# A change to a kernel

A Trainium2 kernel in Tile. Each change is traced through the code before it is run; then its result is given, and at the end why.

## The inputs

From the reference program:

~~~python
D_MODEL = 1024
BATCH = 1
SEQ = 512
DEPTH = 2
N_HEADS = 8
N_KV_HEADS = 2
HEAD_DIM = 64
ATTN_WIDTH = N_HEADS * HEAD_DIM
KV_WIDTH = N_KV_HEADS * HEAD_DIM
WINDOW = 128
BLOCK = 128
ROPE_DIM = HEAD_DIM // 4
ROPE_THETA = 500000.0
CONV_WIDTH = D_MODEL - ATTN_WIDTH
CONV_K = 3
MIX_WIDTH = ATTN_WIDTH + CONV_WIDTH
IN_WIDTH = ATTN_WIDTH + 2 * KV_WIDTH + 3 * CONV_WIDTH
SPLITS = (ATTN_WIDTH, ATTN_WIDTH + KV_WIDTH, ATTN_WIDTH + 2 * KV_WIDTH,
          ATTN_WIDTH + 2 * KV_WIDTH + CONV_WIDTH, ATTN_WIDTH + 2 * KV_WIDTH + 2 * CONV_WIDTH)
N_EXPERT_GROUPS = 4
EXPERTS_PER_GROUP = 8
N_EXPERTS = N_EXPERT_GROUPS * EXPERTS_PER_GROUP
TOP_K = 2
D_EXPERT = 512
MOE_BLOCK = 256
EPS = 1e-6
NEG_INF = -1e30
kernel_name = "hymba_style_hybrid_encoder"
_drawn_inputs = setup_inputs
def setup_inputs(seed: int = 0) -> dict:
    key = jax.random.key(seed)
    ks = jax.random.split(key, 17)
    f32 = jnp.float32
    nrm = lambda k, shape, scale: jax.random.normal(k, shape, f32) * scale
    res_scale = (2.0 * DEPTH) ** -0.5
    return {
        "x": nrm(ks[0], (BATCH, SEQ, D_MODEL), 1.0),
        "norm_mix": 1.0 + nrm(ks[1], (DEPTH, D_MODEL), 0.02),
        "w_in": nrm(ks[2], (DEPTH, D_MODEL, IN_WIDTH), D_MODEL ** -0.5),
        "attn_sink": nrm(ks[3], (DEPTH, N_HEADS), 0.5),
        "conv_w": nrm(ks[4], (DEPTH, CONV_K, CONV_WIDTH), CONV_K ** -0.5),
        "norm_attn_out": 1.0 + nrm(ks[5], (DEPTH, ATTN_WIDTH), 0.02),
        "norm_conv_out": 1.0 + nrm(ks[6], (DEPTH, CONV_WIDTH), 0.02),
        "w_out": nrm(ks[7], (DEPTH, MIX_WIDTH, D_MODEL), MIX_WIDTH ** -0.5 * res_scale),
        "norm_ffn": 1.0 + nrm(ks[8], (DEPTH, D_MODEL), 0.02),
        "w_router_group": nrm(ks[9], (DEPTH, D_MODEL, N_EXPERT_GROUPS), D_MODEL ** -0.5),
        "b_router_group": nrm(ks[10], (DEPTH, N_EXPERT_GROUPS), 0.01),
        "w_router_expert": nrm(ks[11], (DEPTH, D_MODEL, N_EXPERTS), D_MODEL ** -0.5),
        "b_router_expert": nrm(ks[12], (DEPTH, N_EXPERTS), 0.01),
        "w_expert_gate": nrm(ks[13], (DEPTH, N_EXPERTS, D_MODEL, D_EXPERT), D_MODEL ** -0.5),
        "w_expert_up": nrm(ks[14], (DEPTH, N_EXPERTS, D_MODEL, D_EXPERT), D_MODEL ** -0.5),
        "w_expert_down": nrm(ks[15], (DEPTH, N_EXPERTS, D_EXPERT, D_MODEL), D_EXPERT ** -0.5 * res_scale),
        "norm_final": 1.0 + nrm(ks[16], (D_MODEL,), 0.02),
    }
def setup_inputs(seed=0):
    import zlib
    import numpy as np
    out = dict(_drawn_inputs(seed))
    spreads = {}
    factors = {'attn_sink': 8.0,
     'norm_attn_out': 3.4,
     'norm_conv_out': 3.776,
     'norm_ffn': 2.805,
     'b_router_group': 5.68,
     'b_router_expert': 5.755,
     'norm_final': 2.864}
    for name, (base, spread) in spreads.items():
        noise = np.random.default_rng([zlib.crc32(name.encode()), seed]).standard_normal(out[name].shape)
        drawn = base * np.exp(spread * noise) if base else spread * noise
        out[name] = __import__('jax').numpy.asarray(drawn.astype(out[name].dtype))
    for name, factor in factors.items():
        out[name] = (out[name] * factor).astype(out[name].dtype)
    return out
~~~

## The kernel

This version passes the check below. Parts that the changes do not touch are left out, as marked.

~~~python
from contextlib import ExitStack
import numpy as np
import concourse.bass as bass
import concourse.tile as tile
from concourse import mybir
from concourse._compat import with_exitstack
F32 = mybir.dt.float32
F32R = mybir.dt.float32r
BF16 = mybir.dt.bfloat16
I32 = mybir.dt.int32
AF = mybir.ActivationFunctionType
OP = mybir.AluOpType
AX = mybir.AxisListType
P = 128
D = 1024
S = 512
NT = S // P
ND = D // P
DEPTH = 2
H = 8
HD = 64
E = 32
G = 4
EG = 8
DE = 512
NEG = -1e30
EPS = 1e-6
ROPE = 16
HALF = 8
FAR = 65536.0
PAIRS = [r + HALF if r < HALF else r - HALF if r < ROPE else r for r in range(32)]
STATIC = 4
BLOCKS = [
# ... lines 34 to 48 left out
NBLK = len(BLOCKS)
RANK, BASE, SLOTS, OFF, FIRST = [], [], [], [], []
for _b, _blk in enumerate(BLOCKS):
# ... lines 52 to 59 left out
    assert _o == P
assert sorted(RANK) == list(range(E)) and min(SLOTS) == 32 and RANK[:STATIC] == list(range(STATIC))
GROUPS = [(0, 1), (2,), (3, 4), (5, 6), (7, 8), (9, 10), (11, 12), (13,)]
GROUP_OF = {b: j for j, g in enumerate(GROUPS) for b in g}
WHOLE = 3
SUMS = {3: [0], 4: [1, 2], 5: [3, 4]}
MAXB = 32
NROW = 3 + 2 * E
def tiles_of(off, n):
    out = []
    while n:
        w = 128 if n >= 128 else 64 if n >= 64 else 32
        out.append((off, w))
        off, n = off + w, n - w
    return out
# ... lines 75 to 80 left out
C_N = _n
M_N = 2 * S + 3 * P
def shape_constants():
    c = np.zeros((P, C_N), np.float32)
    def put(name, v):
        a, b = _cols[name]
        c[:len(v), a:b] = v
# ... lines 88 to 101 left out
        sel[3 + n * E:3 + n * E + E, 2:] = np.eye(E)
    put("sel", sel)
    put("first", np.eye(E)[:1].T * np.ones((1, E)))
    put("rev", ones * (G - np.arange(G))[None, :])
    a, _ = _cols["rank"]
    c[:E, a] = RANK
    c[:E, a + 1] = force
    c[:E, a + 2] = SLOTS
    m = np.zeros((P, M_N), np.float32)
    pos = np.arange(S, dtype=np.float32)
    inv = np.float32(500000.0) ** (-np.arange(0, ROPE, 2, dtype=np.float32) / np.float32(ROPE))
    ang = pos[:, None] * inv[None, :].astype(np.float32)
    cos, sin = np.cos(ang).astype(np.float32), np.sin(ang).astype(np.float32)
    m[:, :S] = 1.0
    for b in (0, HD):
        for d in range(HALF):
            for r, sign in ((b + d, -1.0), (b + d + HALF, 1.0)):
                m[r, :S] = cos[:, d]
                m[r, S:2 * S] = sign * sin[:, d]
    qi, kj = np.arange(P)[:, None], np.arange(3 * P)[None, :]
    m[:, 2 * S:2 * S + 3 * P] = np.where(np.abs(kj - P - qi) <= P, 0.0, NEG)
    return np.concatenate([c, m], axis=1)
OSPLIT = [(kh, n, kk) for kh in (1, 0) for n in range(2) for kk in range(2)]
STEP = "P P K P S s T0 e T1 t1 n P R t0 w P P V v P P"
LATE = 1
PIN_MOE = NBLK
PINNED = "TG"
HEAD = ("T00 T01 T02 T03 T10 H00 T11 H01 T12 w0 H02 T13 H03 P00 T20 T30 H10 T21 T31 H11 T22 T32 H12 T23 T33 H13 w1 "
        "P01 c0 c1 c2 c3 P10 P11")
HEAD1 = ("f0 f1 f2 w0 T00 T10 H00 T01 T11 H01 f3 T02 T12 H02 T03 T13 H03 w1 P00 T20 T30 H10 T21 T31 H11 P10 "
         "T22 T32 H12 T23 T33 H13 c0 c1 c2 c3 P01 P11")
TURNS = ["BBCCDFBB", "BBBBCCBB"]
AHEAD = [2, 3]
BANKS = [["DF", "AA", "CC", "DF"], ["DF", "AA", "BB", "CC"]]
R_ATT, R_CNV, R_W, R_F, R_L = 0, 4, 8, 20, 28
N4 = 42
N2 = 6
KEEP_MIX, KEEP_OUT, KEEP_ROUTE, KEEP_FIRST, KEEP_SECOND, KEEP_PARTS, KEEP_LATE, KEEP_MOE = 28, 27, 5, 6, 8, 18, 20, 15
class Engine:
    def __init__(self, tc, engine):
        self.tc, self.engine, self.pinned = tc, engine, False
    def __getattr__(self, name):
        fn = getattr(self.engine, name)
        return (lambda *args, **kw: self.tc.keep_in_program_order(fn(*args, **kw))) if self.pinned else fn
@with_exitstack
def trunk(ctx, tc, x_d, norm_mix, w_in, attn_sink, conv_w, norm_attn_out, norm_conv_out, w_out,
          norm_ffn, w_rg, b_rg, w_re, b_re, w_gate, w_up, w_down, norm_final, consts, out, overflow=True):
    nc = tc.nc
    V, A, T, GP = (Engine(tc, e) for e in (nc.vector, nc.scalar, nc.tensor, nc.gpsimd))
    ctx.enter_context(tc.manual_schedule(engines={mybir.EngineType.SP}))
    fix = ctx.enter_context(tc.tile_pool(name="fix", bufs=1))
    t4p = ctx.enter_context(tc.tile_pool(name="t4", bufs=N4))
    t2p = ctx.enter_context(tc.tile_pool(name="t2", bufs=N2))
    smp = ctx.enter_context(tc.tile_pool(name="sm", bufs=1))
    psp = ctx.enter_context(tc.tile_pool(name="ps", bufs=2, space=bass.MemoryType.PSUM))
    def t4(shape, dt=F32):
        return t4p.tile(list(shape), dt, name="t4", tag="t4")
    def t2(shape, dt=F32):
        return t2p.tile(list(shape), dt, name="t2", tag="t2")
    def ps(tag, shape=(P, 512)):
        return psp.tile(list(shape), F32, name=tag, tag=tag, bufs=1 if tag in "DF" else 2)
    def small(name, shape, dt=F32, bufs=1):
        return smp.tile(list(shape), dt, name=name, tag=name, bufs=bufs)
    def f(ap):
        return ap.bitcast(F32)
    todo = []
    live = {}
    mem = {"held": 0, "keep": KEEP_MIX, "routed": -1, "experts": False}
    expert_of = {}
    def rows(w, n):
        return w.rearrange("(k p) c -> p k c", p=P)
    def load(key, shape, src, gate=-1):
        todo.append((key, shape, src, gate))
    FT = [("k", 4), ("v", 5), (("q", 0), 0)]
# ... lines 176 to 180 left out
        for n, (_, c) in enumerate(FT):
# ... lines 182 to 202 left out
    def expert(l, o):
        if (l, o) not in expert_of:
            expert_of[l, o] = nc.values_load(
                perm[l][o:o + 1, 0:1], engines=[mybir.EngineType.SP], min_val=0, max_val=E - 1,
                skip_runtime_bounds_check_because="a permutation of the experts' numbers")
        return expert_of[l, o]
    perm = {}
    def room(key):
        return max(mem["keep"], KEEP_MIX) if key[0] in ("in", "rope", "mask", "out") and mem["experts"] else mem["keep"]
    def pump(most=10 ** 6):
        while most and todo and mem["held"] < N4 - room(todo[-1][0]) and todo[-1][3] <= mem["routed"]:
            key, shape, src, _ = todo.pop()
            if isinstance(src, tuple):
                w, l, o, k0, k1 = src
                if o < STATIC:
                    src = w[l, o][k0:k1]
                else:
                    src = w[l][bass.ds(expert(l, o), 1), k0:k1, :].rearrange("o p f -> (o p) f")
                if len(shape) == 3:
                    src = src.rearrange("(p i) c -> p i c", i=2)
            t = t4(shape)
            nc.sync.dma_start(t[:, S:S + 3 * P] if key[0] == "mask" else t, src)
            live[key] = t
            mem["held"] += 1
            most -= 1
    def keep(n):
        mem["keep"] = n
        pump()
    def done(key):
        del live[key]
        mem["held"] -= 1
        pump()
    x = fix.tile([P, NT, D], F32, name="x")
    cst = fix.tile([P, C_N], F32, name="cst")
    nmix = DEPTH * ND
    npar = nmix + DEPTH * R_L
    par = t2([npar, P])
    sink = fix.tile([P, DEPTH, H], F32, name="sink")
    rb = fix.tile([P, DEPTH, G + E], F32, name="rb")
    wr = fix.tile([P, DEPTH, ND, G + E], F32, name="wr")
    def load_x(t):
        nc.sync.dma_start(x[:, t], x_d[0, t * P:(t + 1) * P, :])
    load_x(0)
    nc.sync.dma_start(cst[:, :P], consts[:, :P])
    nc.sync.dma_start(par[:nmix, :], norm_mix.rearrange("l (r p) -> (l r) p", p=P))
    load_x(1)
    pump(1)
    for t in range(2, NT):
        load_x(t)
    pump(5)
    nc.sync.dma_start(cst[:, P:], consts[:, P:C_N])
    gf = fix.tile([P, DEPTH, ND], F32, name="gf")
    for l in range(DEPTH):
        nc.sync.dma_start(gf[:, l].rearrange("p (c i) -> p c i", i=2), norm_ffn[l].rearrange("(c p i) -> p c i", p=P, i=2))
        b = nmix + l * R_L
        for src, o, n in ((norm_attn_out, R_ATT, 4), (norm_conv_out, R_CNV, 4), (norm_ffn, R_F, ND)):
            nc.sync.dma_start(par[b + o:b + o + n, :], src[l].rearrange("(r p) -> r p", p=P))
        nc.sync.dma_start(par[b + R_W:b + R_W + 12, :], conv_w[l].rearrange("t (r p) -> (t r) p", p=P))
    nc.sync.dma_start(sink, attn_sink[None].broadcast_to([P, DEPTH, H]))
    pump(6)
    nc.sync.dma_start(rb[:, :, :G], b_rg[None].broadcast_to([P, DEPTH, G]))
    nc.sync.dma_start(rb[:, :, G:], b_re[None].broadcast_to([P, DEPTH, E]))
    for l in range(DEPTH):
        nc.sync.dma_start(wr[:, l, :, :G], w_rg[l].rearrange("(k p) e -> p k e", p=P))
        nc.sync.dma_start(wr[:, l, :, G:], w_re[l].rearrange("(k p) e -> p k e", p=P))
    pump()
    def C(name):
        a, b = _cols[name]
        return cst[:, a:b]
    ident, iota = C("id"), C("iota")
    gx = fix.tile([P, DEPTH, ND], F32, name="gx")
    onesf = fix.tile([P, 1], F32, name="onesf")
    V.memset(onesf, 1.0 / 512)
    mhalf = fix.tile([P, 4], F32, name="mhalf")
    V.memset(mhalf, -0.5)
    onesb = fix.tile([P, P], BF16, name="onesb")
    V.memset(onesb, 1.0)
    manyb = fix.tile([P, E], BF16, name="manyb")
    V.memset(manyb, float(E))
    trib = fix.tile([P, P], BF16, name="trib")
    prm = fix.tile([P, npar], F32, name="prm")
    tr = fix.tile([P, NT, 2], F32, name="tr")
    def pin(*engines):
        for e in (V, A, T, GP):
            e.pinned = e in engines
    def late_parameters():
        was = [e for e in (V, A, T, GP) if e.pinned]
        pin(V, T)
        V.tensor_copy(trib, C("tri"))
        V.tensor_copy(tr[:, :, 0], C("tok"))
        pp = ps("F", (P, P))
        T.transpose(pp[:, :npar], par, ident[:npar, :npar])
        V.tensor_copy(prm, pp[:, :npar])
        pin(*was)
    def mixer_norms():
        pp = ps("F", (P, P))
        T.transpose(pp[:, :nmix], par[:nmix], ident[:nmix, :nmix])
        V.tensor_copy(gx.rearrange("p l k -> p (l k)"), pp[:, :nmix])
    def router_weights():
        for l in range(DEPTH):
            was = [e for e in (V, A, T, GP) if e.pinned]
            pin(V, *was)
            V.tensor_tensor(wr[:, l], wr[:, l], prm[:, nmix + l * R_L + R_F:nmix + l * R_L + R_F + ND, None].to_broadcast([P, ND, G + E]),
                            op=OP.mult)
            pin(*was)
    def transpose4(dst, srcs):
        for n, s in enumerate(srcs):
            T.transpose(dst[:, n * P:(n + 1) * P], s, ident)
    def rstd_of(mean, o, engine=GP):
        engine.tensor_scalar(o, mean, EPS, None, op0=OP.add)
        GP.tensor_tensor(o, o, mhalf[:, :o.shape[1]], op=OP.pow)
        return o
    def row_rstd(t, o=None):
        ss = small("ss", [P, 1], bufs=4)
        junk = t2([P, D], BF16)
        A.activation(junk, x[:, t], AF.Square, scale=D ** -0.5, accum_out=ss)
        return rstd_of(ss, small("rstd", [P, 1], bufs=8) if o is None else o)
    def halves_rstd(p):
        ss = small("ssh", [P, 2], bufs=4)
        for n in range(2):
            A.activation(t2([P, 512], BF16), p[n], AF.Square, scale=D ** -0.5, accum_out=ss[:, n:n + 1])
        o = small("rstd", [P, 1], bufs=8)
        GP.tensor_scalar(o, ss[:, 0:1], ss[:, 1:2], EPS, op0=OP.add, op1=OP.add)
        GP.tensor_tensor(o, o, mhalf[:, 0:1], op=OP.pow)
        return o
    def split(src, scale, hi, lo, engine=V):
        if scale is None:
            A.activation(hi, src, AF.Copy)
            engine.tensor_sub(lo, src, f(hi))
        else:
            A.activation(hi, src, AF.Copy, scale=scale)
            V.scalar_tensor_tensor(lo, src, scale, f(hi), op0=OP.mult, op1=OP.subtract)
    def chunk(t, k):
        c = k // 2
        return x[:, t, c * 256:(c + 1) * 256].rearrange("p (q i) -> p i q", i=2)[:, k % 2]
    wsp = {}
    def wsplit(l, n):
        hi, lo = t4([P, ND, P], F32R), t4([P, ND, P], F32R)
        split(live["in", l, n], None, hi, lo, GP if n < 2 and n + l else V)
        wsp[n] = (hi, lo)
        done(("in", l, n))
    def mixer(l, before):
        b0 = nmix + l * R_L
        g_att, g_cnv = prm[:, b0 + R_ATT:b0 + R_ATT + 4], prm[:, b0 + R_CNV:b0 + R_CNV + 4]
        cw = prm[:, b0 + R_W:b0 + R_W + 12].rearrange("p (t c) -> p t c", t=3)
        hhi, hlo = ([t4([P, 2, S], F32R) for _ in range(ND // 2)] for _ in range(2))
        pin(V, A, T)
        def proj(n, p, k0, k1, s=slice(0, S)):
            hi, lo = wsp[n]
            for k in range(k0, k1):
                a, b = hhi[k // 2][:, k % 2, s], hlo[k // 2][:, k % 2, s]
                T.matmul(p[:, s], hi[:, k], a, start=k == 0, stop=False)
                T.matmul(p[:, s], hi[:, k], b, start=False, stop=False)
                T.matmul(p[:, s], lo[:, k], a, start=False, stop=k == ND - 1)
        pp, hp = {}, {}
        rsv = small("rsv", [P, 3, NT])
        tags = list(TURNS[l])
        def stage(what, a, b):
            if what == "f":
                p = before(a)
                if p:
                    A.activation(x[:, a, :512], p[0], AF.Copy)
                    V.tensor_copy(x[:, a, 512:], p[1])
            elif what == "T":
                key = a // 2, b
                if key not in hp:
                    hp[key] = ps(tags.pop(0), (P, 2, 2 * P))
                for i in range(2):
                    T.transpose(hp[key][:, i, a % 2 * P:(a % 2 + 1) * P], x[:, a, (2 * b + i) * P:(2 * b + i + 1) * P], ident)
            elif what == "H":
                p, s = hp.pop((a, b)), slice(a * 2 * P, (a + 1) * 2 * P)
                for i in range(2):
                    split(p[:, i], gx[:, l, 2 * b + i:2 * b + i + 1], hhi[b][:, i, s], hlo[b][:, i, s])
            elif what == "w":
                wsplit(l, a)
            elif what == "P":
                if a not in pp:
                    pp[a] = ps("A")
                proj(a, pp[a], 0, ND, slice(b * 256, b * 256 + 256))
            else:
                A.activation(t2([P, D], BF16), x[:, a], AF.Square, scale=D ** -0.5, accum_out=rsv[:, 0, a:a + 1])
                if a == NT - 1:
                    rstd_of(rsv[:, 0], rsv[:, 1])
                    GP.tensor_mul(rsv[:, 2], rsv[:, 1], rsv[:, 1])
        if l == 0:
            mixer_norms()
        for what in (HEAD, HEAD1)[l].split():
            stage(what[0], int(what[1]), int((what + "0")[2]))
        pin()
        rope, mask = live["rope", l], live["mask", l][:, S:S + 3 * P]
        sq_row = live["mask", l][:, :S]
        cos, sin = rope[:, 0], rope[:, 1]
        st, q = {}, {}
        k2, kl = (t4([P, 2, S], F32R) for _ in range(2))
        v2 = t4([P, NT, 2, 2, HD], F32R)
        yc = [t4([P, 2, S]) for _ in range(2)]
        ya = [t4([P, 2, S]) for _ in range(2)]
        SM, PT, Y = {}, {}, {}
        def half(n):
            return slice(n * HD, (n + 1) * HD)
        pend = []
        def flush():
            while pend:
                pend.pop(0)()
        def normed():
            w = ps("C")
            for t in range(NT):
                T.matmul(w[:, t * P:(t + 1) * P], rsv[:, 1, t:t + 1].to_broadcast([P, P]), ident, start=t == 0,
                         stop=t == NT - 1, skip_group_check=True)
            V.tensor_mul(cos, cos, w)
            V.tensor_mul(sin, sin, w)
            A.activation(sq_row, w, AF.Square)
        pend.append(normed)
        def roped(p, scale, use):
            a, b = t2([P, S]), t2([P, S])
            A.activation(a, p, AF.Copy, scale=scale)
            def rest():
                V.stream_shuffle(b, a, PAIRS)
                GP.tensor_mul(a, a, cos)
                V.tensor_mul(b, b, sin)
                V.tensor_add(a, a, b)
                use(a)
            pend.append(rest)
        def take_k(a):
            for g in range(2):
                r, o = half(g), half(1 - g)
                A.activation(k2[r, g], a[r], AF.Copy)
                V.tensor_sub(kl[r, g], a[r], f(k2[r, g]))
                GP.tensor_copy(k2[o, g], f(k2[r, g]))
                GP.tensor_copy(kl[o, g], f(kl[r, g]))
        def take_q(j, a):
            q[j] = t4([P, 2, S], F32R)
            for hf in range(2):
                r, o = half(hf), half(1 - hf)
                A.activation(q[j][r, hf], a[r], AF.Copy)
                V.tensor_sub(q[j][o, hf], a[r], f(q[j][r, hf]))
        def take_v(a):
            w = ps("A")
            transpose4(w, [a[:, t * P:(t + 1) * P] for t in range(NT)])
            w = w.rearrange("p (t g c) -> p t g c", t=NT, g=2)
            for t in range(NT):
                split(w[:, t], rsv[:, 1, t:t + 1], v2[:, t, :, 0], v2[:, t, :, 1])
        def take(what, p):
            if what == "k":
                roped(p, 1.0, take_k)
            elif what == "v":
                a = t2([P, S])
                A.activation(a, p, AF.Copy)
                pend.append(lambda: take_v(a))
            elif what[0] == "q":
                roped(p, HD ** -0.5, lambda a: take_q(what[1], a))
            elif what[0] == "u":
                st["u"] = t2([P, S])
                V.tensor_mul(st["u"], p, sq_row)
            elif what[0] == "c":
                cu = t4([P, S + 2])
                GP.memset(cu[:, 0:1], 0.0)
                GP.memset(cu[:, S + 1:S + 2], 0.0)
                c, v = what[1], st["u"]
                V.tensor_mul(cu[:, 1:S + 1], p, v)
                A.activation(v, cu[:, 1:S + 1], AF.Copy, scale=cw[:, 1, c:c + 1])
                V.scalar_tensor_tensor(v, cu[:, 0:S], cw[:, 0, c:c + 1], v, op0=OP.mult, op1=OP.add)
                V.scalar_tensor_tensor(v, cu[:, 2:S + 2], cw[:, 2, c:c + 1], v, op0=OP.mult, op1=OP.add)
            else:
                c = what[1]
                V.tensor_mul(yc[c // 2][:, c % 2], p, st["u"])
                sums("c", c, yc[c // 2][:, c % 2])
        ssp = ps("F", (P, 2, NT))
        sqs = t4([P, 2, S])
        def sums(kind, c, y):
            n = 0 if kind == "c" else 1
            if c == 0:
                A.activation(sqs[:, n], y, AF.Square)
                return
            sq = t2([P, S])
            A.activation(sq, y, AF.Square)
            GP.tensor_add(sqs[:, n], sqs[:, n], sq)
            if c < 3:
                return
            def rest():
                for t in range(NT):
                    T.matmul(ssp[:, n, t:t + 1], sqs[:, n, t * P:(t + 1) * P], onesf, start=n == 0 and t == 0,
                             stop=True, skip_group_check=True)
            pend.append(rest)
        def half_rstd(n):
            if n not in rr_of:
                flush()
                o = small("rr", [P, NT], bufs=2)
                if n:
                    rstd_of(ssp[:, n], o, V)
                else:
                    V.tensor_mul(o, ssp[:, n], rsv[:, 2])
                    rstd_of(o, o, V)
                    V.tensor_mul(o, o, rsv[:, 1])
                rr_of[n] = o
            return rr_of[n]
        def span(i):
            return max(i - 1, 0), min(i + 1, NT - 1)
        def scores(u):
            j, i = u
            k0, k1 = span(i)
            w = (k1 - k0 + 1) * P
            nb = small("nb", [P, 4, 2], bufs=3)
            sm = t4([P, 2, 3 * P])
            sp = []
            for hf in range(2):
                s = ps("C")
                g, qs, ks = j // 2, slice(i * P, (i + 1) * P), slice(k0 * P, (k1 + 1) * P)
                T.matmul(s[:, :w], q[j][:, hf, qs], k2[:, g, ks], start=True, stop=False)
                T.matmul(s[:, :w], q[j][:, hf, qs], kl[:, g, ks], start=False, stop=True)
                sp.append(s)
            SM[u] = (sm, nb, sp)
        def greatest(u):
            j, i = u
            k0, k1 = span(i)
            w, m0 = (k1 - k0 + 1) * P, (k0 - i + 1) * P
            sm, nb, sp = SM[u]
            for hf in range(2):
                h = 2 * j + hf
                V.tensor_tensor_reduce(sm[:, hf, :w], sp[hf][:, :w], mask[:, m0:m0 + w], 1.0,
                                       sink[:, l, h:h + 1], OP.add, OP.max, nb[:, 0, hf:hf + 1])
            V.tensor_scalar(nb[:, 1], nb[:, 0], -1.0, None, op0=OP.mult)
            V.tensor_add(nb[:, 3], sink[:, l, 2 * j:2 * j + 2], nb[:, 1])
        def exps(u):
            k0, k1 = span(u[1])
            w = (k1 - k0 + 1) * P
            sm, nb, _ = SM[u]
            for hf in range(2):
                A.activation(sm[:, hf, :w], sm[:, hf, :w], AF.Exp, bias=nb[:, 1, hf:hf + 1],
                             accum_out=nb[:, 2, hf:hf + 1])
            A.activation(nb[:, 3], nb[:, 3], AF.Exp)
        def normalise(u):
            k0, k1 = span(u[1])
            w = (k1 - k0 + 1) * P
            sm, nb, _ = SM[u]
            V.tensor_add(nb[:, 2], nb[:, 2], nb[:, 3])
            V.reciprocal(nb[:, 2], nb[:, 2])
            for hf in range(2):
                V.tensor_scalar(sm[:, hf, :w], sm[:, hf, :w], nb[:, 2, hf:hf + 1], None, op0=OP.mult)
        def turn(u, hf):
            k0, k1 = span(u[1])
            n = k1 - k0 + 1
            if hf == 0:
                PT[u] = t4([P, 2, 3 * P], F32R), t4([P, 2, 3 * P], F32R), {}
            w = PT[u][2][hf] = ps("B")
            transpose4(w, [SM[u][0][:, hf, b * P:(b + 1) * P] for b in range(n)])
        def turned(u, hf):
            k0, k1 = span(u[1])
            n = k1 - k0 + 1
            split(PT[u][2][hf][:, :n * P], None, *(m[:, hf, :n * P] for m in PT[u][:2]))
            if hf:
                del SM[u]
        def values(u):
            j, i = u
            k0, k1 = span(i)
            hi, lo, _ = PT.pop(u)
            y, g = ps("D", (P, 2, P)), j // 2
            Y[u] = y
            for b in range(k1 - k0 + 1):
                c = slice(b * P, (b + 1) * P)
                T.matmul(y, v2[:, k0 + b, g].rearrange("p a c -> p (a c)"), hi[:, :, c], start=b == 0, stop=False,
                         skip_group_check=True)
                T.matmul(y[:HD], v2[:, k0 + b, g, 0], lo[:, :, c], start=False, stop=b == k1 - k0, skip_group_check=True)
        def valued(u):
            j, i = u
            y, s = Y.pop(u), slice(i * P, (i + 1) * P)
            yl = small("yl", [P, P])
            for hf in range(2):
                A.activation(yl[half(hf)], y[HD:, hf], AF.Copy)
                V.tensor_add(ya[j // 2][half(hf), j % 2, s], y[:HD, hf], yl[half(hf)])
            if i == NT - 1:
                sums("a", j, ya[j // 2][:, j % 2])
                del q[j]
        units = {}
        for j in range(4):
            for i in range(NT):
                units[4 + 4 * j + i] = (j, i)
        def step(n, parts, ahead, before):
            a, b = units.get(n), units.get(n - 1)
            for what in STEP.split():
                m = what[0]
                if m == "P":
                    parts.pop(0)()
                elif m == "K":
                    before()
                elif m == "R" and n != 1:
                    flush()
                elif m == "w":
                    ahead()
                elif m in "Ssen" and a:
                    {"S": scores, "s": greatest, "e": exps, "n": normalise}[m](a)
                elif m in "Tt" and b:
                    {"T": turn, "t": turned}[m](b, int(what[1]))
                elif m in "Vv" and b:
                    {"V": values, "v": valued}[m](b)
        wo, rr_of, yhi, ylo = {}, {}, {}, {}
        def ysplit(kh, c):
            n = c // 2
            if c % 2 == 0:
                yhi[kh, n], ylo[kh, n] = (t4([P, 2, S], F32R) for _ in range(2))
            y, g = ((ya, g_att), (yc, g_cnv))[kh]
            split(y[n][:, c % 2], g[:, c:c + 1], yhi[kh, n][:, c % 2], ylo[kh, n][:, c % 2])
        def osplit(kh, n, kk):
            hi, lo = t4([P, 2, S], F32R), t4([P, 2, S], F32R)
            split(live["out", l, kh, n, kk], None, hi, lo, GP)
            wo[kh, n, kk] = (hi, lo)
            done(("out", l, kh, n, kk))
        nf = len(FT)
        PINS = [dict(T=T, V=V, A=A, G=GP)[c] for c in PINNED]
        pin(*PINS)
        def last():
            pass
        for n in range(nf):
            p = pp[n] if n in pp else ps("A")
            def ahead():
                if n + 2 < nf:
                    pin(*(PINS if n >= 2 else [V, A, T]))
                    wsplit(l, n + 2)
                    pin(*PINS)
                else:
                    osplit(*OSPLIT[n + 2 - nf])
                if l == 0 and n == 2:
                    late_parameters()
                if l == 0 and n == 10:
                    router_weights()
            def part(k):
                if n not in pp:
                    proj(n, p, k, k + 1)
                if n == nf - 1 and k > 4:
                    ysplit(1, k - 5)
            step(n, [lambda k=k: part(k) for k in range(ND)], ahead, last)
            def last(n=n, p=p):
                take(FT[n][0], p)
                del wsp[n]
# ... lines 637 to 640 left out
        def out_part(kh, n, t, rr):
            p = ps("A")
            s = slice(t * P, (t + 1) * P)
            def part(k0, k1):
                for k in range(k0, k1):
                    hi, lo = wo[kh, n, k // 2]
                    yh, yl = (m[kh, k // 2][:, k % 2, s] for m in (yhi, ylo))
                    T.matmul(p, yh, hi[:, k % 2], start=k == 0, stop=False)
                    T.matmul(p, yh, lo[:, k % 2], start=False, stop=False)
                    T.matmul(p, yl, hi[:, k % 2], start=False, stop=k == 3)
                if k1 == 4:
                    xs = x[:, t, n * 512:(n + 1) * 512]
                    V.scalar_tensor_tensor(xs, p, rr()[:, t:t + 1], xs, op0=OP.mult, op1=OP.add)
            return part
        def out_group(*a):
            out_part(*a)(0, 4)
# ... lines 657 to 666 left out
        def ra():
            return half_rstd(1)
# ... lines 669 to 672 left out
        for t in range(e):
# ... lines 674 to 684 left out
            rt.mean(t)
        pin(T, A, GP)
        part = out_part(0, 0, e, ra)
        part(0, 2)
# ... lines 689 to 691 left out
        part(2, 4)
        pin(T, A, GP, V)
        for kh in range(2):
            rt.logits(e - 1, kh)
# ... lines 696 to 713 left out
        rt.ranks(e)
        counts(rt.st)
        rt.gather(e - 1, 1)
        for kh in range(2):
            rt.gather(e, kh)
        return rt.st
    def router(l):
        L = small("L", [P, NT, G + E])
# ... lines 722 to 731 left out
        rk = ps("D", (P, NT, E))
        xp, xt, lg, pg = {}, {}, [], {}
        ss2 = small("ss2", [P, 2])
        class rt:
            def mean(t, n=None):
                if n is None:
                    row_rstd(t, tr[:, t, 1:2])
                    return
                junk = t2([P, 512], BF16)
                A.activation(junk, x[:, t, n * 512:(n + 1) * 512], AF.Square, scale=D ** -0.5, accum_out=ss2[:, n:n + 1])
                if n:
                    o = tr[:, t, 1:2]
                    GP.tensor_scalar(o, ss2[:, 0:1], ss2[:, 1:2], EPS, op0=OP.add, op1=OP.add)
                    GP.tensor_tensor(o, o, mhalf[:, 0:1], op=OP.pow)
            def turn(t, kh):
                p = ps("B")
                transpose4(p, [x[:, t, (kh * 4 + k) * P:(kh * 4 + k + 1) * P] for k in range(4)])
                xp[t, kh] = p
            def taken(t, kh, engine=A):
                xt[t, kh] = t2([P, 4, P])
                p = xp.pop((t, kh)).rearrange("p (k t) -> p k t", k=4)
                if engine is A:
                    A.activation(xt[t, kh], p, AF.Copy)
                else:
                    V.tensor_copy(xt[t, kh], p)
            def logits(t, kh):
                if not lg:
                    lg.append(ps("C", (P, NT, G + E)))
                w = xt.pop((t, kh))
                for k in range(4):
                    T.matmul(lg[0][:, t], w[:, k], wr[:, l, kh * 4 + k], start=t == 0 and kh == 0 and k == 0,
                             stop=kh == 1 and k == 3, skip_group_check=True)
            def choose(t):
                V.scalar_tensor_tensor(L[:, t], lg[0][:, t], tr[:, t, 1:2], rb[:, l], op0=OP.mult, op1=OP.add)
                w = small("w4", [P, 2, G], bufs=2)
                V.tensor_reduce(v[:, 0, t:t + 1], L[:, t, :G], axis=AX.X, op=OP.max)
                V.scalar_tensor_tensor(w[:, 0], L[:, t, :G], v[:, 0, t:t + 1], rev, op0=OP.is_ge, op1=OP.mult)
                V.tensor_reduce(v[:, 3, t:t + 1], w[:, 0], axis=AX.X, op=OP.max)
                V.tensor_scalar(w[:, 1], rev, v[:, 3, t:t + 1], 1.0, op0=OP.is_equal, op1=OP.subtract)
                V.scalar_tensor_tensor(me[:, t].rearrange("p (g e) -> p g e", g=G),
                                       w[:, 1, :, None].to_broadcast([P, G, EG]), -NEG,
                                       L[:, t, G:].rearrange("p (g e) -> p g e", g=G), op0=OP.mult, op1=OP.add)
                V.max(m8[:, t], me[:, t])
                V.max_index(i8[:, t], m8[:, t], me[:, t])
                V.tensor_scalar(oh1[:, t], io32, i8[:, t, 0:1], None, op0=OP.is_equal)
                V.scalar_tensor_tensor(ab[:, t], io32, i8[:, t, 1:2], oh1[:, t], op0=OP.is_equal, op1=OP.add)
            def ranks(t):
                V.tensor_scalar(far[:, t], ab[:, t, :n0], -FAR, FAR, op0=OP.mult, op1=OP.add)
                for u in range(t):
                    T.matmul(rk[:, t], onesb, ab[:, u], start=u == 0, stop=False)
                T.matmul(rk[:, t], trib, ab[:, t], start=t == 0, stop=True)
                for e in range(n0):
                    V.tensor_scalar(oh[:, t, OFF[e]:OFF[e] + SLOTS[e]], iota[:, :SLOTS[e]], rk[:, t, e:e + 1],
                                    far[:, t, e:e + 1], op0=OP.subtract, op1=OP.is_equal)
                V.tensor_scalar(oh2[:, t], io32, i8[:, t, 1:2], None, op0=OP.is_equal)
            def gather(t, kh):
                if t == 0:
                    pg[kh] = ps("FC"[kh], (P, 4, P))
                for k in range(4):
                    T.matmul(pg[kh][:, k], chunk(t, kh * 4 + k), oh[:, t], start=t == 0 and k == 0,
                             stop=t == NT - 1, skip_group_check=True)
            st = dict(ranks=ranks, gather=gather, pg=pg, L=L, v=v, oh1=oh1, oh2=oh2, wk=wk, me=me, ge=ge, rks=rks, gt=gt, ab=ab, m8=m8, oh=oh, rk=rk)
        return rt
    def counts(q):
        ab = q["ab"]
        a0 = _cols["rank"][0]
        p = ps("B", (P, 4 + E))
        kc, kr = p[:, :4], p[:, 4:]
        T.matmul(kc[:E, 0:1], ident[:E, :E], cst[:E, a0 + 1:a0 + 2], start=True, stop=False)
        for t in range(NT):
            T.matmul(kc[:E, 0:1], ab[:, t], manyb[:, 0:1], start=False, stop=t == NT - 1)
        T.matmul(kr[:E], C("first")[:E], C("force")[:E], start=True, stop=False)
        for t in range(NT):
            T.matmul(kr[:E], manyb, ab[:, t], start=False, stop=t == NT - 1)
        q.update(kc=kc, kr=kr)
    def order(l, q):
# ... lines 808 to 811 left out
        above = small("above", [E, E], BF16)
        V.tensor_scalar(above, kr[:E], sc[:, 0:1], None, op0=OP.is_lt)
        rp = ps("B", (P, E))
        T.matmul(rp, onesb[:E], above, start=True, stop=True)
        mt = small("mt", [E, E])
        V.tensor_scalar(mt, rp[:E], cst[:E, a0:a0 + 1], None, op0=OP.is_equal)
        pf = small("pf", [E, E])
        V.tensor_tensor(pf, mt, iota[:E, :E], op=OP.mult)
        V.tensor_reduce(sc[:, 1:2], pf, axis=AX.X, op=OP.add)
        pm = small("perm", [E, 1], I32, bufs=2)
        V.tensor_copy(pm, sc[:, 1:2])
        perm[l] = pm
        mem["routed"] = l
        q.update(sc=sc, mt=mt)
    def route(l, q):
        v, rk, rks, ge, sv, mt = q["v"], q["rk"], q["rks"], q["ge"], q["me"], q["mt"]
        V.tensor_copy(rks, rk)
        bp = ps("D", (P, 3, E))
        for n, name in enumerate(("slots", "base", "order")):
            T.matmul(bp[:, n], C(name)[:E].to_broadcast([E, P]), mt, start=True, stop=True)
        bc = [bp[:, n, None, :].to_broadcast([P, NT, E]) for n in range(3)]
        V.tensor_tensor(ge, rks, bc[0], op=OP.is_ge)
        V.scalar_tensor_tensor(sv, ge, FAR, rks, op0=OP.mult, op1=OP.add)
        V.tensor_tensor(sv, sv, bc[1], op=OP.add)
        for t in range(NT):
            for n, oh in ((0, q["oh1"]), (1, q["oh2"])):
                V.tensor_tensor_reduce(q["wk"][:, t], sv[:, t], oh[:, t], 1.0, 0.0, OP.mult, OP.add, v[:, 16 + n, t:t + 1])
        rows_b = small("rowsb", [P, 2, E])
        V.tensor_copy(rows_b[:, 0], bp[:, 0])
        V.tensor_copy(rows_b[:, 1], bp[:, 2])
        q.update(rows=rows_b)
    def gates(q):
        v, wk, m8 = q["v"], q["wk"], q["m8"]
        def col(n):
            return v[:, n, :]
        w = small("g4", [P, NT, G])
        V.tensor_tensor(w, q["L"][:, :, :G], v[:, 0, :, None].to_broadcast([P, NT, G]), op=OP.subtract)
        A.activation(w, w, AF.Exp)
        V.tensor_tensor(col(8), m8[:, :, 1], m8[:, :, 0], op=OP.subtract)
        A.activation(col(8), col(8), AF.Exp)
        V.tensor_reduce(col(1), w, axis=AX.X, op=OP.add)
        V.reciprocal(col(2), col(1))
        V.tensor_scalar(col(9), col(8), 1.0, None, op0=OP.add)
        V.reciprocal(col(9), col(9))
        V.tensor_tensor(col(10), col(2), col(9), op=OP.mult)
        V.tensor_tensor(col(11), col(10), col(8), op=OP.mult)
        gt = q["gt"]
        io32 = iota[:, None, :E].to_broadcast([P, NT, E])
        ob = q["rows"][:, 1, None, :].to_broadcast([P, NT, E])
        for n, oh in ((0, q["oh1"]), (1, q["oh2"])):
            V.tensor_tensor(wk, oh, ob, op=OP.mult)
            V.tensor_reduce(col(18 + n), wk, axis=AX.X, op=OP.add)
            V.tensor_tensor(wk, io32, v[:, 18 + n, :, None].to_broadcast([P, NT, E]), op=OP.is_equal)
            V.tensor_tensor(gt if n == 0 else wk, wk, v[:, 10 + n, :, None].to_broadcast([P, NT, E]), op=OP.mult)
        V.tensor_add(gt, gt, wk)
        return gt
    def past(q):
        ab, sc = q["ab"], q["sc"]
        cn = ps("B", (P, 4))
        a0 = _cols["rank"][0]
        for t in range(NT):
            T.matmul(cn[:E, 0:1], ab[:, t], onesb[:, 0:1], start=t == 0, stop=t == NT - 1)
        T.matmul(cn[:E, 1:2], q["mt"], cst[:E, a0 + 2:a0 + 3], start=True, stop=True)
        V.tensor_copy(sc[:, 3:4], cn[:E, 1:2])
        V.tensor_tensor(sc[:, 2:3], cn[:E, 0:1], sc[:, 3:4], op=OP.subtract)
        V.tensor_scalar(sc[:, 5:6], sc[:, 2:3], 0.0, None, op0=OP.is_gt)
        for b in range(1, 4):
            V.tensor_scalar(sc[:, 6:7], sc[:, 2:3], float(P * b), None, op0=OP.is_gt)
            V.tensor_tensor(sc[:, 5:6], sc[:, 5:6], sc[:, 6:7], op=OP.add)
        nbb = t2([E, P])
        V.tensor_copy(nbb, sc[:, 5:6].to_broadcast([E, P]))
        return nbb
    def places(q, nbb):
        v, oh1, oh2, wk = (q[n] for n in ("v", "oh1", "oh2", "wk"))
        def col(n):
            return v[:, n, :]
        bp = ps("B", (P, E + 1))
        T.matmul(bp, nbb, C("below")[:E], start=True, stop=True)
        bs = small("bs", [P, E + 1])
        V.tensor_copy(bs, bp)
        rb_ = small("rowso", [P, E])
        V.scalar_tensor_tensor(rb_, bs[:, :E], float(P), q["rows"][:, 0], op0=OP.mult, op1=OP.subtract)
        V.tensor_scalar(rb_, rb_, 1.0, None, op0=OP.add)
        ov = q["me"]
        V.tensor_tensor(ov, q["rks"], rb_[:, None, :].to_broadcast([P, NT, E]), op=OP.add)
        V.tensor_tensor(ov, ov, q["ge"], op=OP.mult)
        for n, oh in ((0, oh1), (1, oh2)):
            V.tensor_tensor(wk, oh, ov, op=OP.mult)
            V.tensor_reduce(col(20 + n), wk, axis=AX.X, op=OP.add)
            V.tensor_scalar(col(20 + n), col(20 + n), -1.0, None, op0=OP.add)
# ... lines 902 to 905 left out
        V.tensor_reduce(et, eb, axis=AX.X, op=OP.add)
# ... lines 907 to 910 left out
    def spill(l, q, et, nblk):
        v, xs = q["v"], q["xs"]
        def col(n):
            return v[:, n, :]
        jc = small("jc", [P, 1])
        V.memset(jc, 0.0)
        wbuf = [t4([P, D]) for _ in range(4)]
        with tc.If(nblk > 0), tc.For_i(0, nblk, 1):
            e1 = small("e1", [1, MAXB])
            V.tensor_scalar(e1, iota[0:1, :MAXB], jc[0:1, 0:1], None, op0=OP.is_equal)
            V.tensor_tensor(e1, e1, et, op=OP.mult)
            ef = small("ef", [1, 1])
            V.tensor_reduce(ef, e1, axis=AX.X, op=OP.add)
# ... lines 924 to 928 left out
            js = small("js", [P, 1])
            V.tensor_scalar(js, jc, float(P), None, op0=OP.mult)
            for n in range(2):
                V.tensor_scalar(sl[:, n], col(20 + n), js, None, op0=OP.subtract)
            oh = t2([P, NT, P], F32R)
            og = t2([P, NT, P])
            wk1 = t2([P, NT, P])
            for t in range(NT):
                V.tensor_scalar(oh[:, t], iota[:, :P], sl[:, 0, t:t + 1], None, op0=OP.is_equal)
                V.tensor_scalar(wk1[:, t], iota[:, :P], sl[:, 1, t:t + 1], None, op0=OP.is_equal)
                V.tensor_scalar(og[:, t], f(oh[:, t]), v[:, 10, t:t + 1], None, op0=OP.mult)
                V.scalar_tensor_tensor(og[:, t], wk1[:, t], v[:, 11, t:t + 1], og[:, t], op0=OP.mult, op1=OP.add)
                V.tensor_tensor(oh[:, t], f(oh[:, t]), wk1[:, t], op=OP.add)
            hg, hr = t4([P, ND, P]), t4([P, D])
            for n in range(2):
                p = ps("B")
                for t in range(NT):
                    for i in range(2):
                        T.matmul(p, oh[:, t], xs[t][i][:, n * 4:(n + 1) * 4].rearrange("p c q -> p (c q)"),
                                 start=t == 0 and i == 0, stop=t == NT - 1 and i == 1)
                V.tensor_copy(hr[:, n * 512:(n + 1) * 512], p)
            so = small("so", [P, 2])
# ... lines 951 to 953 left out
                p = ps("B")
# ... lines 955 to 958 left out
            pg, pu = ps("A"), ps("A")
# ... lines 960 to 970 left out
            p = ps("B")
# ... lines 972 to 984 left out
                p = ps("B")
# ... lines 986 to 994 left out
    def moe(l, before):
        hg, tg, yy, ohq = {}, {}, {}, {}
        g_ffn = gf[:, l]
        st = {}
        def onehot(j):
            b, w = GROUPS[j][0], len(GROUPS[j]) * P
            sq = small("sq", [P, 2, NT], bufs=2)
            GP.tensor_scalar(sq, q["v"][:, 16:18, :], -float(b * P), None, op0=OP.add)
            oh = t4([P, NT, 2 * P], F32R)
            io = iota[:, :w]
            for t in range(NT):
                V.tensor_scalar(oh[:, t, :w], io, sq[:, 0, t:t + 1], None, op0=OP.is_equal)
                V.scalar_tensor_tensor(oh[:, t, :w], io, sq[:, 1, t:t + 1], f(oh[:, t, :w]), op0=OP.is_equal, op1=OP.add)
            ohq[j] = oh
        def gather1(b, c0, c1):
            if c0 == 0:
                hg[b] = t4([P, ND, P])
            j = GROUP_OF[b]
            s = (b - GROUPS[j][0]) * P
            for c in range(c0, c1, 2):
                p = ps("B", (P, 2, P))
                for cc in range(2):
                    for t in range(NT):
                        T.matmul(p[:, cc], chunk(t, c + cc), f(ohq[j][:, t, s:s + P]), start=t == 0, stop=t == NT - 1)
                for cc in range(2):
                    A.activation(hg[b][:, c + cc], p[:, cc], AF.Copy, scale=g_ffn[:, c + cc:c + cc + 1])
        def parts(t):
            xt = x[:, t].rearrange("p (c q i) -> p c i q", c=4, i=2)
            hi, lo = t4([P, 4, 2, P], F32R), t4([P, 4, 2, P], F32R)
            A.activation(hi, xt, AF.Copy)
            V.tensor_sub(lo, xt, f(hi))
            q["xs"][t] = [m.rearrange("p c i q -> p (c i) q") for m in (hi, lo)]
        def gather(j, c):
            b, w = GROUPS[j][0], len(GROUPS[j]) * P
            if c % 4 == 0:
                hg.setdefault(b, []).append(t4([P, 4, 2 * P]))
            p = ps("B", (P, 2, 2 * P))
            for cc in range(2):
                for t in range(NT):
                    for i in range(2):
                        T.matmul(p[:, cc, :w], q["xs"][t][i][:, c + cc], ohq[j][:, t, :w], start=t == 0 and i == 0,
                                 stop=t == NT - 1 and i == 1)
            for cc in range(2):
                A.activation(hg[b][c // 4][:, c % 4 + cc, :w], p[:, cc, :w], AF.Copy, scale=g_ffn[:, c + cc:c + cc + 1])
        def hidden(b, k):
            if b < WHOLE:
                return hg[b][:, k]
            b0 = GROUPS[GROUP_OF[b]][0]
            return hg[b0][k // 4][:, k % 4, (b - b0) * P:(b - b0 + 1) * P]
        def table():
            tab = st["tab"] = t2([P, NT, NROW], F32R)
            V.tensor_copy(tab[:, :, 0:2], tr)
            V.tensor_sub(tab[:, :, 2], tr[:, :, 1], f(tab[:, :, 1]))
            V.tensor_copy(tab[:, :, 3:3 + E], st["gt"])
            V.tensor_sub(tab[:, :, 3 + E:], st["gt"], f(tab[:, :, 3:3 + E]))
        def rows_of(j):
            w = len(GROUPS[j]) * P
            p = ps("B", (P, 2 * P))
            for t in range(NT):
                T.matmul(p[:NROW, :w], st["tab"][:, t], ohq[j][:, t, :w], start=t == 0, stop=t == NT - 1)
            st["rows"] = t2([NROW, 2 * P])
            A.activation(st["rows"][:, :w], p[:NROW, :w], AF.Copy)
        def slots(j):
            m = len(GROUPS[j])
            p = ps("B", (P, 2, 2 + E))
            for n in range(m):
                T.matmul(p[:, n], st["rows"][:, n * P:(n + 1) * P], C("sel")[:NROW], start=True, stop=True)
            g = small("tg", [P, 2, 3], bufs=4)
            V.tensor_copy(g[:, :m, :2], p[:, :m, :2])
            for n, b in enumerate(GROUPS[j]):
                tg[b] = g[:, n]
                for o in range(FIRST[b], FIRST[b] + len(BLOCKS[b])):
                    for s, w in tiles_of(OFF[o], SLOTS[o]):
                        V.tensor_copy(g[s:s + w, n, 2:3], p[s:s + w, n, 2 + o:3 + o])
# ... lines 1069 to 1072 left out
            pg, pu = ps("A"), ps("A")
# ... lines 1074 to 1091 left out
            p = ps("B")
# ... lines 1093 to 1112 left out
        def combine(b, t, tags="DF"):
            yhi, ylo, gm = yy[b]
            for n in range(2):
                s = slice(n * 512, (n + 1) * 512)
                p = ps(tags[n])
                T.matmul(p, gm[:, t * P:(t + 1) * P], yhi[:, s], start=True, stop=False)
                T.matmul(p, gm[:, t * P:(t + 1) * P], ylo[:, s], start=False, stop=True)
                V.tensor_add(x[:, t, s], x[:, t, s], p)
        sums = {}
        def begin(t):
            sums[t] = [ps(tag) for tag in BANKS[l][t]]
            for n in range(2):
                T.matmul(sums[t][n], ident, x[:, t, n * 512:(n + 1) * 512], start=True, stop=False)
        def finish(t):
            yhi, ylo, gm = yy[NBLK - 1]
            if t not in sums:
                begin(t)
            for n in range(2):
                s = slice(n * 512, (n + 1) * 512)
                T.matmul(sums[t][n], gm[:, t * P:(t + 1) * P], yhi[:, s], start=False, stop=False)
                T.matmul(sums[t][n], gm[:, t * P:(t + 1) * P], ylo[:, s], start=False, stop=True)
            return sums[t]
# ... lines 1135 to 1141 left out
        def rest():
            route(l, q)
            onehot(0)
            st["gt"] = gates(q)
            table()
        def first():
            gather1(1, 0, 2)
            rows_of(0)
            gather1(1, 2, 4)
            slots(0)
        def both(*what):
            return lambda: [fn() for fn in what]
        def all_parts():
            mem["keep"] = KEEP_PARTS
            for t in range(NT):
                parts(t)
# ... lines 1158 to 1201 left out
    def nothing(t):
        pass
    before = nothing
    for l in range(DEPTH):
        before = moe(l, before)
# ... lines 1207 to 1219 left out
_INS = ["x", "norm_mix", "w_in", "attn_sink", "conv_w", "norm_attn_out", "norm_conv_out", "w_out", "norm_ffn",
        "w_router_group", "b_router_group", "w_router_expert", "b_router_expert", "w_expert_gate", "w_expert_up",
        "w_expert_down", "norm_final"]
_OUTS = [((1, S, D), "float32")]
def build(shapes, **kw):
    import concourse.bacc as _bacc
    nc = _bacc.Bacc("TRN2", target_bir_lowering=False, num_devices=1)
    args = []
    for name in _INS + ["consts"]:
        args.append(nc.dram_tensor(f"in_{name}_dram", shapes[f"in_{name}_dram"], F32, kind="ExternalInput").ap())
    for i, (shape, dtype) in enumerate(_OUTS):
        args.append(nc.dram_tensor(f"out_{i}_dram", shape, mybir.dt.from_np(np.dtype(dtype)), kind="ExternalOutput").ap())
    with tile.TileContext(nc, schedule_with_timeline_sim=True) as tc:
        trunk(tc, *args, **kw)
    return nc
def kernel(**inputs):
    from concourse.bass_utils import run_bass_kernel_spmd as _run
    arrays = {f"in_{name}_dram": np.ascontiguousarray(inputs[name]) for name in _INS}
    arrays["in_consts_dram"] = shape_constants()
    nc = build({k: a.shape for k, a in arrays.items()})
    res = _run(nc, [arrays], core_ids=[0])
    return res.results[0]["out_0_dram"]
~~~

## The check

Each version is built for the chip and then run in the instruction-level simulator with its race detector on. The run must end, and the outputs must be finite and agree with the reference within bounds. A version can fail by a data race, a semaphore race, a deadlock, NaN or inf, wrong values, a read of memory that it has not written, or a refusal by the build. The simulator fills memory that was never written with NaN and refuses most reads of bytes that still belong to an earlier tile. Tile gives a tile its slot at its first write; tiles of one tag take their slots in the order in which the code first writes them, while other ready work may be reordered; a deadlock over slots is found when the kernel is built. The race detector takes semaphore waits and drains, with what follows from them, as order. Queue order serves between TensorE's matmuls and transposes, except in the row-tile case below; on another engine it does not order a compute instruction's write after an earlier compute instruction's read, whatever the distance. It also counts as data races, when nothing orders them, two engines on one PSUM bank and 32-partition quadrant, reads included; two matmuls from different row tiles of one tiling mode into one bank and quadrant; and two Pool instructions in which different Q7 cores both read or both write the same 16 partitions, the cores being counted from each operand's start partition. A wait on an engine's compute instruction covers its earlier compute instructions. Most reads of SBUF or PSUM bytes last written under another tensor's name are refused, padding included.

## Change 1, to the kernel above

~~~diff
--- before.py
+++ after.py
@@ -126,10 +126,10 @@
 LATE = 1
 PIN_MOE = NBLK
 PINNED = "TG"
-HEAD = ("T00 T01 T02 T03 T10 H00 T11 H01 T12 w0 H02 T13 H03 P00 T20 T30 H10 T21 T31 H11 T22 T32 H12 T23 T33 H13 w1 "
-        "P01 c0 c1 c2 c3 P10 P11")
+HEAD = ("z40 T00 T01 T02 T03 z08 T10 H00 T11 H01 T12 w0 H02 T13 H03 w1 z16 P00 T20 T30 H10 T21 T31 H11 T22 T32 H12 T23 T33 "
+        "H13 P01 P10 P11")
 HEAD1 = ("f0 f1 f2 w0 T00 T10 H00 T01 T11 H01 f3 T02 T12 H02 T03 T13 H03 w1 P00 T20 T30 H10 T21 T31 H11 P10 "
-         "T22 T32 H12 T23 T33 H13 c0 c1 c2 c3 P01 P11")
+         "T22 T32 H12 T23 T33 H13 P01 P11")
 TURNS = ["BBCCDFBB", "BBBBCCBB"]
 AHEAD = [2, 3]
 BANKS = [["DF", "AA", "CC", "DF"], ["DF", "AA", "BB", "CC"]]
@@ -232,6 +232,7 @@
         del live[key]
         mem["held"] -= 1
         pump()
+    fix.tile([P, 32], F32, name="gap")
     x = fix.tile([P, NT, D], F32, name="x")
     cst = fix.tile([P, C_N], F32, name="cst")
     nmix = DEPTH * ND
@@ -277,6 +278,7 @@
     V.memset(mhalf, -0.5)
     onesb = fix.tile([P, P], BF16, name="onesb")
     V.memset(onesb, 1.0)
+    A.activation(small("ss", [P, 1], bufs=4), onesf, AF.Copy)
     manyb = fix.tile([P, E], BF16, name="manyb")
     V.memset(manyb, float(E))
     trib = fix.tile([P, P], BF16, name="trib")
@@ -371,8 +373,11 @@
                     T.transpose(hp[key][:, i, a % 2 * P:(a % 2 + 1) * P], x[:, a, (2 * b + i) * P:(2 * b + i + 1) * P], ident)
             elif what == "H":
                 p, s = hp.pop((a, b)), slice(a * 2 * P, (a + 1) * 2 * P)
+                g = [gx[:, l, 2 * b + i:2 * b + i + 1] for i in range(2)]
                 for i in range(2):
-                    split(p[:, i], gx[:, l, 2 * b + i:2 * b + i + 1], hhi[b][:, i, s], hlo[b][:, i, s])
+                    A.activation(hhi[b][:, i, s], p[:, i], AF.Copy, scale=g[i])
+                for i in range(2):
+                    V.scalar_tensor_tensor(hlo[b][:, i, s], p[:, i], g[i], f(hhi[b][:, i, s]), op0=OP.mult, op1=OP.subtract)
             elif what == "w":
                 wsplit(l, a)
             elif what == "P":
@@ -380,14 +385,19 @@
                     pp[a] = ps("A")
                 proj(a, pp[a], 0, ND, slice(b * 256, b * 256 + 256))
             else:
-                A.activation(t2([P, D], BF16), x[:, a], AF.Square, scale=D ** -0.5, accum_out=rsv[:, 0, a:a + 1])
-                if a == NT - 1:
-                    rstd_of(rsv[:, 0], rsv[:, 1])
-                    GP.tensor_mul(rsv[:, 2], rsv[:, 1], rsv[:, 1])
-        if l == 0:
-            mixer_norms()
+                z = ps("B", (P, P))
+                for _ in range(10 * a + b):
+                    T.matmul(z, onesb, onesb, start=True, stop=True)
+        def squares():
+            junk = t2([P, D], BF16)
+            for t in range(NT):
+                A.activation(junk, x[:, t], AF.Square, scale=D ** -0.5, accum_out=rsv[:, 0, t:t + 1])
+            rstd_of(rsv[:, 0], rsv[:, 1])
+            GP.tensor_mul(rsv[:, 2], rsv[:, 1], rsv[:, 1])
         for what in (HEAD, HEAD1)[l].split():
             stage(what[0], int(what[1]), int((what + "0")[2]))
+            if l == 0 and what == "z40":
+                mixer_norms()
         pin()
         rope, mask = live["rope", l], live["mask", l][:, S:S + 3 * P]
         sq_row = live["mask", l][:, :S]
@@ -453,7 +463,8 @@
                 roped(p, HD ** -0.5, lambda a: take_q(what[1], a))
             elif what[0] == "u":
                 st["u"] = t2([P, S])
-                V.tensor_mul(st["u"], p, sq_row)
+                A.activation(st["u"], p, AF.Copy)
+                GP.tensor_mul(st["u"], st["u"], sq_row)
             elif what[0] == "c":
                 cu = t4([P, S + 2])
                 GP.memset(cu[:, 0:1], 0.0)
@@ -585,8 +596,10 @@
                     parts.pop(0)()
                 elif m == "K":
                     before()
-                elif m == "R" and n != 1:
+                elif m == "R" and n > 2:
                     flush()
+                elif m == "R" and n == 1:
+                    squares()
                 elif m == "w":
                     ahead()
                 elif m in "Ssen" and a:
@@ -595,6 +608,8 @@
                     {"T": turn, "t": turned}[m](b, int(what[1]))
                 elif m in "Vv" and b:
                     {"V": values, "v": valued}[m](b)
+            if n == 2:
+                flush()
         wo, rr_of, yhi, ylo = {}, {}, {}, {}
         def ysplit(kh, c):
             n = c // 2
~~~

### Trace

1. The diff, hunk by hunk.
- `HEAD` gains `z40`, `z08` and `z16`, moves `w1` earlier and drops `c0`..`c3`. `HEAD1` drops `c0`..`c3`.
- A `fix` tile `gap`, [P, 32], is requested and bound to no name.
- One ScalarE copy reads `onesf` and writes an `ss` tile.
- Stage `H` issues both ScalarE products and then both VectorE differences, on `hhi`, `hlo` and the `hp` bank.
- The `else` stage now takes `ps("B", (P, P))` and runs `10 * a + b` matmuls on `onesb`. The mean squares move to `squares()`, with one shared t2 `junk`. `mixer_norms()` moves to after `z40`.
- `u` becomes a ScalarE copy out of PSUM and a GpSimd multiply in SBUF.
- `flush()` no longer runs at `R` for n = 0 or 2. At n = 1 `R` calls `squares()`, and step 2 flushes at its end.

2. `gap`: is it read before being written? Nothing names it again, so no access exists. It is 128 bytes per partition.

3. Early ScalarE copy: are its bytes written? `V.memset(onesf, 1.0 / 512)` stands a few lines above, and Tile adds the wait between engines. The result is never read. It takes one of the four `ss` slots, and having no reader it frees that slot at completion.

4. Stage decoding. `stage(what[0], int(what[1]), int((what + "0")[2]))` gives z40: a=4, b=0, 40 matmuls; z08: a=0, b=8, 8 matmuls; z16: a=1, b=6, 16 matmuls. Each output is [128, 128] fp32, inside one 2 KiB bank. `onesb` is a full bf16 tile set by `V.memset(onesb, 1.0)`. Every matmul has `start=True, stop=True`, so each overwrites; the result has no reader. The operands are legal.

5. PSUM slots of tag B in layer 0. `ps` uses `bufs=1 if tag in "DF" else 2`, so B has two. `TURNS[0]` is "BBCCDFBB", popped once per new key:
- T00, key (0,0): B.
- T01, key (0,1): B.
- T02 and T03, keys (0,2) and (0,3): C, C.
- T20 takes D, T21 F, T22 and T23 B.

First writes of tag B on the new `HEAD`, in code order: z40, T00, T01, z08, then z16, T22, T23. z40 takes slot 0. T00 takes slot 1. T01 needs a slot again and gets slot 0 once the forty z40 matmuls finish, since that tile has no other accessor. z08 is the fourth.

6. Which slot can z08 have? Key (0,0) sits in slot 1 and key (0,1) in slot 0. Tile (0,0) is accessed by T00, by T10 (`hp[key][:, i, a % 2 * P:...]` with a=1 and key `a // 2` = 0, so the second column half), and by H00. Tile (0,1) is accessed by T01, T11 and H01. A slot comes free only when all accessors of its tile are done.
The list reads `z40 T00 T01 T02 T03 z08 T10 H00 T11 H01`. So T10, H00, T11 and H01 are all still ahead when z08 asks for a third B bank.

7. Can TensorE run T10 before z08 and so free the slot? `mixer` calls `pin(V, A, T)` before the loop over `HEAD`, and unpinning comes only after it (`pin()`). With `T.pinned` true, each call passes through `self.tc.keep_in_program_order(fn(*args, **kw))`, both `T.matmul` and `T.transpose`. z08 therefore precedes T10 and T11 on TensorE.
The cycle:
- z08's first matmul needs the release of tile (0,0) or (0,1).
- Release of (0,0) needs H00's four instructions. These read `p[:, i]`, 256 columns wide, so both T00 and T10 must have written.
- T10 stands behind z08 in the TensorE order. For (0,1) the same holds of H01 and T11.
Neither edge can be removed by reordering VectorE or ScalarE work.

8. Does the earlier list avoid this? Its head `T00 T01 T02 T03 T10 H00` makes no third B request before H00, and its next B requests are T22 and T23, after H00 and H01. So the two-slot count fits it, and the conflict comes from z08's place. Had z08 stood after H00, slot 1 would have been free. z16 does stand after H00 and H01: with z08 granted one slot, the other would be available.

9. `mixer_norms()` after `z40`: it takes F, transposes `par[:nmix]` and copies to `gx`. F's next users are T21's bank and later `late_parameters`. H00 reads `gx` after this write. This closes.

10. Regrouped `H`: each `hlo` difference reads `f(hhi...)` written by the preceding ScalarE pair. Both engines read the same bank, but Tile tracks and serializes same-bank accesses of two engines, so the order is present.

11. `squares()` at n = 1: does `rsv` get written before its reader? `normed` is first in `pend`, and no flush runs at n = 0 or n = 1. The flush at the end of step 2 follows `squares()` in step 1. `rsv[:, 0]` gets all four columns, then `rstd_of` fills `rsv[:, 1]` and the multiply `rsv[:, 2]`. `junk` is a t2 tile rewritten by ScalarE four times; Tile tracks the write after write. `take_k` and `take_v` come behind `normed` in `pend`, so `cos`, `sin` and `rsv` are ready for them. `scores` starts at n = 4, after the flush of n = 3 has run `take_q` for the first q.

12. `u`: PSUM is read only by ScalarE. `GP.tensor_mul(st["u"], st["u"], sq_row)` has SBUF operands alone, which meets the rule in the Trainium skill's PSUM page that GpSimd cannot touch PSUM. Each core works on its own 16 partitions there.

13. `w1` moved before `z16`: `wsplit` needs two more t4 slots sooner. Eight `hhi`/`hlo` tiles, four split tiles and at most N4 − KEEP_MIX = 14 loads make 26 of 42. No shortage arises.

14. Weighing. The only fault found is z08, and it holds on every schedule: two B banks, both held by half-written transposes whose second halves are pinned behind the instruction that wants a third bank. The build's slot allocation would meet this before any simulated value exists. The forecast is a deadlock over PSUM slots of tag B in layer 0's head, found when the kernel is built.

Verdict before the run: it deadlocks (chance of passing: 4 in 100).

### Result

The version deadlocked.

~~~text
DeadlockException: Deadlock detected!
Tile jc_11486 (needed by I-11487, InstMemset from kernel.py::931) is waiting for a slot of tag 'jc' (without tag= or offset=, a tile's tag is its name) of pool 'sm' (bufs=1); all of that tag's slots are held by jc_5706.
Tile B_211 (needed by I-212, InstMatmult from kernel.py::145) is waiting for a slot of tag 'B' (without tag= or offset=, a tile's tag is its name) of pool 'ps' (bufs=2); all of that tag's slots are held by B_199, B_202.
If the tiles on a line above must be live at the same time, raise bufs= for their tag or give some of them another tag.
  line 1254, in kernel: nc = build({k: a.shape for k, a in arrays.items()})
  line 1247, in build: with tile.TileContext(nc, schedule_with_timeline_sim=True) as tc:
~~~

## Trying a fix

Step 7 found it: B_211 is z08's tile, refused its slot at line 145 by B_199 and B_202, the (0,0) and (0,1) transposes; jc_11486 waits behind that stall. Tag A is idle until P00, so it can serve every z stage in place.

~~~diff
--- before.py
+++ after.py
@@ -386,5 +386,5 @@
                 proj(a, pp[a], 0, ND, slice(b * 256, b * 256 + 256))
             else:
-                z = ps("B", (P, P))
+                z = ps("A", (P, P))
                 for _ in range(10 * a + b):
                     T.matmul(z, onesb, onesb, start=True, stop=True)
~~~

Tag B again serves only T00, T01, T22 and T23. Tag A's two slots go to z40, z08, z16, P00 and P10 in that order; the three z tiles have no readers, so each slot returns when its matmuls end. The later deferred flush adds t2 pressure, but par, junk, two copies and one shuffle tile make five of six. A hidden fault elsewhere in the change remains the main risk. Chance of passing: 84 in 100.

The patched version passed the check.

The pass confirms that the head closes once the z stages take tag A. The patch cures the fault: all 64 filler matmuls keep their places in `HEAD`. Tag A's two banks now serve the fillers before P00, whose matmuls already followed them in the pinned TensorE order. "Tag B again serves only T00, T01, T22 and T23" holds for layer 0's head alone; `turn` later takes `ps("B")`. The other hunks were not tested singly, and the patched version was not run on a chip.

## Why change 1 failed

The deciding rule is that a request for a slot cannot be met when the release of every slot of its tag waits on instructions ordered behind the asker. It comes from the printed code, the two banks that `ps` gives and the program order that `keep_in_program_order` sets, together with Tile giving a slot at the first write.

Before the change, no B request stood between T01 and H01, so the two transpose tiles could be finished and read before T22 asked.

On a chip. The build stops while the instructions are being ordered, so no program exists and nothing reaches a chip.

The trace in hindsight. Steps 5 to 7 decided it, and they hold. Recounts agree: 40, 8 and 16 matmuls; four instructions in H00; 8 + 4 + 14 = 26 of 42 t4 slots.

Step 11 uses `FT`, which is partly left out, but needs only its three printed entries. The patched version keeps the changes of steps 9 to 13, so the moved `mixer_norms()`, the regrouped `H`, `squares()`, the `u` path and the earlier `w1` passed the check together. Step 8's alternative place for z08 was not run.

To carry over. When a new tile takes a tag inside a sequence kept in program order, count that tag's first writes in code order against its slots, and check whether every tile holding one still has a write or read that must come after the new request.
